# A change to a kernel

A Trainium2 kernel in raw Bass for eight cores. Each change is traced through the code before it is run; then its result is given, and at the end why.

## The inputs

From the reference program:

~~~python
D_MODEL = 2048
BATCH = 2
SEQ = 4096
DEPTH = 4
DEC_BATCH = 8
DEC_SEQ = 16
PAST_LEN = 4096
CHUNK = 64
CONV_DIM = D_MODEL // 4
CONV_WIDTH = 31
SWA_HEAD_DIM = 64
SWA_DIM = D_MODEL // 2
SWA_HEADS = SWA_DIM // SWA_HEAD_DIM
SWA_KV_HEADS = 2
SWA_GROUP = SWA_HEADS // SWA_KV_HEADS
SWA_KV_DIM = SWA_KV_HEADS * SWA_HEAD_DIM
WINDOW = 128
WIN_CHUNKS = WINDOW // CHUNK
MEM_TOKENS = 256
MEM_HEADS = 4
MEM_DIM = D_MODEL // 4
MEM_HEAD_DIM = MEM_DIM // MEM_HEADS
MIX_DIM = CONV_DIM + SWA_DIM + MEM_DIM
NUM_BUCKETS = 32
MAX_DISTANCE = 128
EPS = 1e-6
NEG_INF = -1e30
SWA_SCALE = SWA_HEAD_DIM ** -0.5
MEM_SCALE = MEM_HEAD_DIM ** -0.5
IN_SPLITS = (CONV_DIM, CONV_DIM, CONV_DIM, SWA_DIM, SWA_KV_DIM, SWA_KV_DIM, SWA_DIM, MEM_DIM, MEM_DIM)
IN_DIM = sum(IN_SPLITS)
def setup_inputs(seed: int = 0) -> dict:
    key = jax.random.key(seed)
    ks = jax.random.split(key, 24)
    f32 = jnp.float32
    n = lambda k, s: jax.random.normal(k, s, f32)
    n_win = min(WINDOW, PAST_LEN)
    return {
        "x_prompt": n(ks[0], (BATCH, SEQ, D_MODEL)),
        "x_sample": n(ks[1], (DEC_BATCH, DEC_SEQ, D_MODEL)),
        "mem_prompt": n(ks[2], (BATCH, MEM_TOKENS, D_MODEL)),
        "cache_swa_k": n(ks[3], (DEPTH, DEC_BATCH, n_win, SWA_KV_HEADS, SWA_HEAD_DIM)),
        "cache_swa_v": n(ks[4], (DEPTH, DEC_BATCH, n_win, SWA_KV_HEADS, SWA_HEAD_DIM)),
        "cache_conv": 0.5 * n(ks[5], (DEPTH, DEC_BATCH, CONV_WIDTH - 1, CONV_DIM)),
        "cache_mem_k": n(ks[6], (DEPTH, DEC_BATCH, MEM_TOKENS, MEM_HEADS, MEM_HEAD_DIM)),
        "cache_mem_v": n(ks[7], (DEPTH, DEC_BATCH, MEM_TOKENS, MEM_HEADS, MEM_HEAD_DIM)),
        "norm_g": 1.0 + 0.02 * n(ks[8], (DEPTH, D_MODEL)),
        "w_in": n(ks[9], (DEPTH, D_MODEL, IN_DIM)) * D_MODEL ** -0.5,
        "conv_w": n(ks[10], (DEPTH, CONV_WIDTH, CONV_DIM)) * CONV_WIDTH ** -0.5,
        "conv_b": 0.02 * n(ks[11], (DEPTH, CONV_DIM)),
        "conv_ln_g": 1.0 + 0.02 * n(ks[12], (DEPTH, CONV_DIM)),
        "conv_ln_b": 0.02 * n(ks[13], (DEPTH, CONV_DIM)),
        "w_pw": n(ks[14], (DEPTH, CONV_DIM, CONV_DIM)) * CONV_DIM ** -0.5,
        "b_pw": 0.02 * n(ks[15], (DEPTH, CONV_DIM)),
        "swa_sinks": n(ks[16], (DEPTH, SWA_HEADS)),
        "mem_norm_g": 1.0 + 0.02 * n(ks[17], (DEPTH, D_MODEL)),
        "w_mem_kv": n(ks[18], (DEPTH, D_MODEL, 2 * MEM_DIM)) * D_MODEL ** -0.5,
        "rel_bias": 0.5 * n(ks[19], (NUM_BUCKETS, SWA_HEADS)),
        "w_out": n(ks[20], (DEPTH, MIX_DIM, D_MODEL)) * MIX_DIM ** -0.5,
        "final_norm_g": 1.0 + 0.02 * n(ks[21], (D_MODEL,)),
    }
~~~

## The kernel

This version passes the check below. Parts that the changes do not touch are left out, as marked.

~~~python
import numpy as np
from contextlib import ExitStack
import concourse.bass as bass
import concourse.mybir as mybir
from concourse.bass_utils import run_bass_kernel_spmd
F32 = mybir.dt.float32
BF16 = mybir.dt.bfloat16
U8 = mybir.dt.uint8
ALU = mybir.AluOpType
AF = mybir.ActivationFunctionType
AX = mybir.AxisListType
L = 4
D = 2048
KC = 16
TW = 1536
TWS = TW + 16
NCH = 38
NPAR = 172
EPS = 1e-6
NEG = -1e30
NSLOT = 6
def prepare(x_prompt, x_sample, mem_prompt, cache_swa_k, cache_swa_v, cache_conv, cache_mem_k,
# ... lines 23 to 60 left out
    def pc(v, n):
        return np.asarray(v, np.float32).reshape(n, 128).T
# ... lines 63 to 75 left out
    def t5_np(rel):
        half, exact = 16, 8
        side = np.where(rel > 0, half, 0)
        n = np.abs(rel)
        nf = np.maximum(n, 1).astype(np.float32)
        large = exact + (np.log(nf / np.float32(exact)) / np.float32(np.log(128 / 8)) * np.float32(half - exact)).astype(np.int32)
        large = np.minimum(large, half - 1)
        return side + np.where(n < exact, n, large)
# ... lines 84 to 127 left out
def kernel(**inputs):
    in_maps = prepare(**inputs)
    nc = build_program()
    res = run_bass_kernel_spmd(nc, in_maps, core_ids=list(range(8)))
    return assemble(res.results)
# ... lines 133 to 159 left out
def main_start(l):
    return 128 * (l + 1)
def thirds(t0, parts):
    n = (TW - t0) // 64
    out = []
    for i in range(parts):
        k = n // parts + (1 if i < n % parts else 0)
        out.append((t0, 64 * k + (16 if i == parts - 1 else 0)))
        t0 += 64 * k
    return out
def main_tiles(l):
    return thirds(main_start(l), 3)
def key_tiles(l):
    return thirds(128 * l, 4 if l == 0 else 3)
def glu_tiles(l):
    t = main_tiles(l)
    if l == 0:
        return [(96, 512), (608, 480), (1088, 464)]
    return [(t[0][0] - 32, t[0][1] + 32)] + t[1:]
def value_groups(l):
    j = list(range(l, 12)) + ["s"]
    return [j[i:i + 4] for i in range(0, len(j), 4)]
def tiles_of(l, m):
    return glu_tiles(l) if m < 8 else main_tiles(l)
def kind_of(m):
    return "val" if m < 4 else "glu" if m < 8 else "gate" if m < 12 or 22 <= m < 30 or m >= 34 else "q" if m < 22 else "cq"
def gate_slot(m):
    return m - 8 if m < 12 else m - 18 if m < 30 else m - 22
def swa_items(l):
    return [(c, half) for c in range(2 * (l + 1), 24) for half in range(2)] + [("s", 0)]
def mem_items(l):
    return list(range(l + 1, 12)) + ["s"]
def unit(m, i):
    return ("in", m, i)
def out_units():
    return [(m, i) for m in range(12) for i in range(3)] + [(m, i) for i in range(3) for m in range(12, 16)]
def plan(l):
# ... lines 197 to 233 left out
    for u in range(12):
# ... lines 235 to 242 left out
        if u < nb:
            st.append(("mnrm", u))
        if i == 0 and c < 3:
            st.append(("dg", c + 1))
        if u < nb:
# ... lines 248 to 265 left out
PLAN = [(l,) + s for l in range(L) for s in plan(l)]
# ... lines 267 to 281 left out
def final_key(s):
    l, kind = s[0], s[1]
    return ("mv", l, 1) if kind == "mv" else (kind, l) + s[2:]
def ring_table():
    order, last = [], {}
    for n, s in enumerate(PLAN):
        for b in blocks_of(s):
            if b not in last:
                order.append(b)
            last[b] = n
    return order, {k: (i % NSLOT, i // NSLOT) for i, k in enumerate(order)}, last
def attention_numbers():
    no = {}
    for s in PLAN:
        if s[1] in ("qk", "mqk"):
            no[(s[1], s[0], s[2])] = len(no)
    return no
ATT = attention_numbers()
# ... lines 300 to 303 left out
    def take(key, bank):
        table[key] = (bank, held[bank])
        held[bank] += 1
    def rotate(key, name, banks):
        take(key, banks[rr[name] % len(banks)])
        rr[name] += 1
# ... lines 310 to 343 left out
def th_table():
    no, end = {}, []
    for s in PLAN:
        l, kind = s[0], s[1]
        if kind == "in" and kind_of(s[2]) == "glu":
            no[s] = len(end)
            end.append(("in", l, s[2] - 4, s[3]))
        elif kind == "in" and kind_of(s[2]) == "gate":
            no[s] = len(end)
            end.append(("in", l, s[2], s[3]))
# ... lines 354 to 358 left out
NORM_ORDER = list(range(12)) + ["s"]
def place(parts, limit):
    off, out = 0, {}
    for name, shape, dt in parts:
        nb = int(np.prod(shape[1:])) * (2 if dt == BF16 else 4)
        off = (off + 63) // 64 * 64
        out[name] = (off, nb, shape, dt)
        off += nb
    assert off <= limit, (off, limit)
    return out
RQ, RU, RD, RK, RP = 22784, 12416, 15872, 6208, 10240
PARTS = {
# ... lines 371 to 375 left out
    "u": place([("uT", [128, 4, TWS], BF16)], RU),
    "xo": place([("xo%d" % i, [128, 512], F32) for i in range(6)], RU),
    "xn1": place([("xn", [128, KC, 128], F32)], RU),
    "swa": place([("bias", [128, 8, 192], F32), ("bias_s", [128, 2, 144], F32), ("sx0", [128, 4, 193], F32),
# ... lines 380 to 391 left out
NXO = 6
NTH = 2
def build_program():
    nc = bass.Bass("TRN2", target_bir_lowering=False)
    with ExitStack() as es:
        build_body(nc, es)
    mybir.codegen_inst_isa_subclasses(nc)
    return nc
def build_body(nc, es):
    def din(name, shape):
        return nc.dram_tensor(name, list(shape), F32, kind="ExternalInput").ap()
    def dout(name, shape):
        return nc.dram_tensor(name, list(shape), F32, kind="ExternalOutput").ap()
# ... lines 405 to 415 left out
    xscr = nc.dram_tensor("xscr", [128, KC, TWS], F32).ap()
    def sb(name, shape, dt):
        return es.enter_context(nc.sbuf_tensor(name, list(shape), dt))
# ... lines 419 to 422 left out
    ru = sb("ru", [128, RU], U8)
# ... lines 424 to 457 left out
    psb = [es.enter_context(nc.psum_tensor("ps%d" % i, [128, 512], F32)) for i in range(8)]
    def carve(region, part, name):
        off, nb, shape, dt = PARTS[part][name]
        ap = region[:, off:off + nb].bitcast(dt)
        return ap.rearrange("p (a b) -> p a b", a=shape[1]) if len(shape) == 3 else ap
# ... lines 463 to 475 left out
    sqt = [carve(rp, "sqt", "sqt%d" % i) for i in range(2)]
    xo = [carve(ru, "xo", "xo%d" % i) for i in range(NXO)]
    xn = [carve(rd, "xn0", "xn"), carve(ru, "xn1", "xn"), carve(rp, "xn2", "xn")]
    sqn = carve(rd, "xn0", "sq")
# ... lines 480 to 491 left out
    def memnT(l):
        return memnT0 if l == 0 else memnT_later
    def mst(target, k):
        return mst_first[k % 2] if target == 0 else mst_later[k % 2]
    def acc(l):
        return acc_f if l + 1 == L else acc_l
    def xfin(m):
        return xf_lo[:, m, :] if m < 12 else xf_hi[:, m - 12, :]
    sem = lambda name: es.enter_context(nc.semaphore(name))
# ... lines 501 to 516 left out
    lnr_set = sem("lnr_set"); cen_set = sem("cen_set"); cvn_set = sem("cvn_set"); hpar_set = sem("hpar_set"); pw_done = sem("pw_done")
    xo_land = [sem("xo_land%d" % i) for i in range(NXO)]
    xo_st = [sem("xo_st%d" % i) for i in range(NXO)]
    xo_got = sem("xo_got"); sq_add = sem("sq_add"); rstd_set = sem("rstd_set"); h_scaled = sem("h_scaled")
    y_set = sem("y_set"); y_st = sem("y_st")
# ... lines 522 to 532 left out
    for s in PLAN:
        for k in [s] if s[1] == "in" and kind_of(s[2]) == "gate" else [s + (c,) for c in range(4)] if s[1] == "lnb" else []:
            th_count[k] = len(th_count) + 1
    def wait_full(e, key):
        b, k = bank[key]
        e.wait_ge(ps_full[b], k + 1)
        return psb[b]
    def wait_freed(e, key):
        b, k = bank[key]
        e.wait_ge(ps_free[b], k + 1)
    def freed(key):
        return ps_free[bank[key][0]]
    def scaled_tiles(l, upto):
        return 3 * (l - 1) + sum(1 for t0, n in key_tiles(l) if t0 < upto)
    def swa_first(l):
        return ATT[("qk", l, 0)]
    def swa_keys(l, a):
        c = swa_items(l)[a][0]
        t = c // 2
        return (t - 1, t, 0) if c % 2 == 0 else (t, t - 1, 64)
    def pv_wait(e, no):
        l, kind, a = ATT_ITEMS[no]
        if kind == "mqk":
            wait_full(e, ("mo", l, a))
        else:
            c, half = swa_items(l)[a]
            if c != "s" and half == 0:
                e.wait_ge(pv_half, half_no[(l, c)] + 1)
            else:
                wait_full(e, ("o", l, c))
    ATT_ITEMS = [(k[1], k[0], k[2]) for k in ATT]
    half_no = {k: i for i, k in enumerate((l, c) for l in range(L) for c in range(2 * (l + 1), 24))}
    exp_no = {no: i for i, no in enumerate(exp_order)}
    def exp_count(no):
        return exp_no[no] + 1
    with nc.Block() as block:
        @block.gpsimd
        def _(e):
            def fetch(n):
# ... lines 572 to 574 left out
                if n >= NSLOT:
                    old = ring_order[n - NSLOT]
                    if old[0] == "mv" and old[2] < 3:
                        e.wait_ge(mv_part, 3 * old[1] + old[2] + 1)
                    else:
# ... lines 580 to 583 left out
            def caches(l):
                e.dma_start(out=ksT[:, 0:128], in_=ckT_d[l]).then_inc(cache_land, 16)
                e.dma_start(out=cvb[:], in_=cv_d[l]).then_inc(cache_land, 16)
                e.dma_start(out=cmkb[:], in_=cmkT_d[l]).then_inc(cache_land, 16)
                e.dma_start(out=cmvb[:], in_=cmv_d[l]).then_inc(cache_land, 16)
                e.dma_start(out=wpw[:], in_=w_pw_d[l].rearrange("p (m f) -> p m f", m=4)).then_inc(cache_land, 16)
# ... lines 590 to 597 left out
            for i, s in enumerate(PLAN):
                l, kind = s[0], s[1]
                if kind == "out" and s[2] > 0:
                    m, t = s[2], s[3]
                    t0, n = main_tiles(l)[t]
# ... lines 603 to 606 left out
                        e.wait_ge(sq_add, add_no[(l, m - 1, t)] + 1)
                    e.tensor_tensor(out=acc(l)[:, a0:a0 + n], in0=acc(l)[:, a0:a0 + n], in1=sqt[r % 2][:, 0:n], op=ALU.add).then_inc(sq_add, 1)
                elif kind == "in" and s == (0, "in", 14, 2):
                    caches(0)
                elif kind == "pw" and s[2] == 2 and l + 1 < L:
                    wait_full(e, ("pw", l, 2, 3))
                    caches(l + 1)
                for n in after.get(i, ()):
                    fetch(n)
        @block.sync
        def _(e):
            e.dma_start(out=par[0][:], in_=params_d[0]).then_inc(par_land, 16)
            def load_norm(j):
                k = NORM_ORDER.index(j)
                if k >= 3:
                    e.wait_ge(norm_done, k - 2)
                if j == "s":
                    e.dma_start(out=xn[k % 3][:, :, 0:16], in_=xT_d[:, :, TW:TWS]).then_inc(xn_land[k % 3], 16)
                else:
                    e.dma_start(out=xn[k % 3], in_=xT_d[:, :, j * 128:(j + 1) * 128]).then_inc(xn_land[k % 3], 16)
            def load_mem(s):
                k = mst_no[s]
                q = s[2]
                if k >= 2:
                    p = mst_order[k - 2]
                    if p[1] == "msq":
                        e.wait_ge(msq_set, p[2] + 1)
                    else:
                        e.wait_ge(mem_set, 4 * p[3] + p[2] + 1)
                target = 0 if s[1] == "msq" else s[3]
                e.dma_start(out=mst(target, k), in_=memT_d[:, 4 * q:4 * q + 4, :]).then_inc(mst_land[k % 2], 16)
            def stored(l):
                for i in range(NXO):
                    n = sum(1 for k in range(len(xo_order)) if k % NXO == i and xo_order[k][0] < l)
                    if n:
                        e.wait_ge(xo_st[i], 16 * n)
            def load_xo(k):
                l, m, i = xo_order[k]
                t0, n = main_tiles(l)[i]
                if k >= NXO and xo_order[k - NXO][0] + 1 < L:
                    e.wait_ge(xo_st[k % NXO], 16 * (k // NXO))
                    e.wait_ge(xo_got, k - NXO + 1)
                elif k >= NXO:
                    wait_freed(e, ("out",) + xo_order[k - NXO])
                src = xT_d if l == 0 else xscr
                e.dma_start(out=xo[k % NXO][:, 0:n], in_=src[:, m, t0:t0 + n]).then_inc(xo_land[k % NXO], 16)
            load_norm(0)
            load_norm(1)
            load_norm(2)
            e.dma_start(out=snk[:], in_=sinks_d.rearrange("l p c -> p l c")).then_inc(const_land, 16)
            e.dma_start(out=fpar[:], in_=fparams_d).then_inc(const_land, 16)
            for j in NORM_ORDER[3:]:
                load_norm(j)
            for s in PLAN:
                l, kind = s[0], s[1]
                if kind in ("msq", "mem"):
                    if mst_no[s] == 0:
                        load_mem(mst_order[0])
                    if mst_no[s] + 1 < len(mst_order):
                        t = mst_order[mst_no[s] + 1]
                        if not (t[1] == "mem" and t[2] == 0 and t[3] > 0):
                            load_mem(t)
                elif kind == "mk" and s[2] == 0:
                    e.dma_start(out=cc32[:], in_=ccT_d[l]).then_inc(cc_land, 16)
                    e.dma_start(out=ocs_o[l][:, :, 0:14], in_=ccT_d[l][:, :, 16:30]).then_inc(cache_st, 16)
                    e.dma_start(out=oks_o[l][:, 0:112], in_=ckT_d[l][:, 16:128]).then_inc(cache_st, 16)
                    e.dma_start(out=ovs_o[l][0:112, :], in_=cv_d[l][16:128, :]).then_inc(cache_st, 16)
                    if l + 1 < L:
                        e.dma_start(out=par[(l + 1) % 2][:], in_=params_d[l + 1]).then_inc(par_land, 16)
                elif kind == "mv":
                    for h in range(4):
                        wait_freed(e, ("mk", l, h))
                        e.dma_start(out=omk_o[l][:, h, :], in_=kvs[h % 2][:, 0:256]).then_inc(kv_st[h % 2], 16)
                    for mt in range(2):
                        wait_freed(e, ("mv", l, mt))
                        e.dma_start(out=omv_o[l][:, mt, :], in_=kvs[mt][:, :]).then_inc(kv_st[mt], 16)
                    if l == 0:
                        e.wait_ge(norm_done, len(NORM_ORDER))
                    else:
                        e.wait_ge(h_scaled, 3 * l)
                    e.wait_ge(kvb_set, 6 * (l + 1))
                    e.wait_ge(kv_st[0], 48 * (l + 1))
                    e.wait_ge(kv_st[1], 48 * (l + 1))
                    e.dma_start(out=bias.rearrange("p a b -> p (a b)"), in_=bias_d).then_inc(bias_land, 16)
                    e.dma_start(out=bias_s.rearrange("p a b -> p (a b)"), in_=bias_s_d).then_inc(bias_land, 16)
                elif kind == "key" and s[2] == len(key_tiles(l)) - 1:
                    wait_freed(e, ("key", l, s[2]))
                    e.dma_start(out=okp_o[l], in_=k32[:, 0:128]).then_inc(key_st, 16)
                    e.dma_start(out=oks_o[l][:, 112:128], in_=k32[:, 128:144]).then_inc(key_st, 16)
                elif kind == "in" and s[2] == 14 and s[3] == 2:
                    wait_freed(e, ("vtok", l, len(value_groups(l)) - 1))
                    e.dma_start(out=ovp_o[l], in_=v32).then_inc(key_st, 16)
                    e.dma_start(out=ovs_o[l][112:128, :], in_=vs32[:]).then_inc(key_st, 16)
                elif kind == "conv" and s[2:] == (0, 1):
                    e.wait_ge(u_scaled, l + 1)
                    e.dma_start(out=ocp_o[l], in_=u32[:, :, 0:30]).then_inc(conv_st, 16)
                    e.dma_start(out=ocs_o[l][:, :, 14:30], in_=u32[:, :, 30:46]).then_inc(conv_st, 16)
                elif kind == "pw" and s[2] == 0:
                    wait_full(e, ("conv", l, 3, 2))
                    stored(l)
                    for k in range(48 * l, 48 * l + 5):
                        load_xo(k)
                elif kind == "out":
                    m, i = s[2], s[3]
                    k = xo_no[(l, m, i)]
                    t0, n = main_tiles(l)[i]
                    if l + 1 < L:
                        wait_freed(e, ("out", l, m, i))
                        e.dma_start(out=xscr[:, m, t0:t0 + n], in_=xo[k % NXO][:, 0:n]).then_inc(xo_st[k % NXO], 16)
                    if k + 5 < 48 * (l + 1):
                        load_xo(k + 5)
                    if k == 48 * l + 2 and l + 1 < L:
                        e.wait_ge(ln_out, 12 * (l + 1))
                        load_mem((l, "mem", 0, l + 1))
                elif kind == "y":
                    m = s[2]
                    e.wait_ge(y_set, m + 2)
                    e.dma_start(out=yT_o[:, m, :], in_=xfin(m)).then_inc(y_st, 16)
                    if m == 0:
                        e.dma_start(out=ysT_o, in_=xsf).then_inc(y_st, 16)
            e.wait_ge(y_st, 16 * (KC + 1))
            e.wait_ge(kv_st[0], 48 * L)
            e.wait_ge(kv_st[1], 48 * L)
            e.wait_ge(conv_st, 32 * L)
            e.wait_ge(key_st, 64 * L)
            e.wait_ge(cache_st, 48 * L)
            stored(L - 1)
        @block.tensor
        def _(e):
            def begin(key):
                b, k = bank[key]
                if k:
                    e.wait_ge(ps_free[b], k)
                return psb[b]
            def full(key):
                return ps_full[bank[key][0]]
            def weights(b):
                s, k = slot[b]
                e.wait_ge(w_land[s], 16 * (k + 1))
                return ring[s]
            e.wait_ge(ones_set, 1)
            e.wait_ge(cast_land, 32)
            for s in PLAN:
                l, kind = s[0], s[1]
                if kind == "norm":
                    j = s[2]
                    n = 16 if j == "s" else 128
                    e.wait_ge(norm_sq, NORM_ORDER.index(j) + 1)
                    ps = begin(("norm", l, j))
                    for c in range(KC):
                        mm = e.matmul(ps[:, 0:n], lhsT=onesD[:], rhs=sqn[:, c, 0:n], start=(c == 0), stop=(c == KC - 1))
                    mm.then_inc(full(("norm", l, j)), 1)
                elif kind == "msq":
                    q = s[2]
                    e.wait_ge(msq_set, q + 1)
                    if q == 0:
                        begin(("msq", l))
                    ps = psb[bank[("msq", l)][0]]
                    for c in range(4):
                        mm = e.matmul(ps[:, 0:256], lhsT=onesD[:], rhs=sqm[:, c, :], start=(q == 0 and c == 0), stop=(q == 3 and c == 3))
                    if q == 3:
                        mm.then_inc(full(("msq", l)), 1)
                    else:
                        mm.then_inc(msq_mm, 1)
                elif kind == "mk":
                    w = weights(("mk", l, s[2]))
                    e.wait_ge(mem_set, 4 * (l + 1))
                    ps = begin(("mk", l, s[2]))
                    for kc in range(KC):
                        mm = e.matmul(ps[:, 0:256], lhsT=w[:, kc * 128:(kc + 1) * 128], rhs=memnT(l)[:, kc, :], start=(kc == 0), stop=(kc == KC - 1))
                    mm.then_inc(full(("mk", l, s[2])), 1)
                elif kind == "mv":
                    ps = [begin(("mv", l, mt)) for mt in range(2)]
                    for b in range(4):
                        w = weights(("mv", l, b))
                        for k in range(4):
                            kc = 4 * b + k
                            for mt in range(2):
                                mm = e.matmul(ps[mt][:, :], lhsT=memnT(l)[:, kc, mt * 128:(mt + 1) * 128], rhs=w[:, k * 512:(k + 1) * 512],
                                              start=(kc == 0), stop=(kc == KC - 1))
                                if kc == KC - 1:
                                    mm.then_inc(full(("mv", l, mt)), 1)
                        if b < 3:
                            mm.then_inc(mv_part, 1)
                elif kind == "key":
                    i = s[2]
                    t0, n = key_tiles(l)[i]
                    w = weights(("in", l, 12))
                    if l == 0:
                        e.wait_ge(norm_done, min((t0 + n + 127) // 128, 13))
                    else:
                        e.wait_ge(h_scaled, scaled_tiles(l, t0 + n))
                    ps = begin(("key", l, i))
                    for kc in range(KC):
                        mm = e.matmul(ps[:, 0:n], lhsT=w[:, kc * 128:(kc + 1) * 128], rhs=hT[:, kc, t0:t0 + n], start=(kc == 0), stop=(kc == KC - 1))
                    mm.then_inc(full(("key", l, i)), 1)
                elif kind == "vtok":
                    g = value_groups(l)[s[2]]
                    w = weights(("in", l, 13))
                    if l == 0:
                        e.wait_ge(norm_done, 13 if g[-1] == "s" else g[-1] + 1)
                    else:
                        e.wait_ge(h_scaled, scaled_tiles(l, TWS if g[-1] == "s" else 128 * g[-1] + 128))
                    ps = begin(("vtok", l, s[2]))
                    for x, j in enumerate(g):
                        t0, n = (TW, 16) if j == "s" else (128 * j, 128)
                        for kc in range(KC):
                            mm = e.matmul(ps[0:n, x * 128:(x + 1) * 128], lhsT=hT[:, kc, t0:t0 + n], rhs=w[:, kc * 128:(kc + 1) * 128],
                                          start=(kc == 0), stop=(kc == KC - 1))
                    mm.then_inc(full(("vtok", l, s[2])), 1)
                elif kind == "in":
# ... lines 818 to 938 left out
                elif kind == "conv":
                    c, i = s[2], s[3]
                    t0, n = main_tiles(l)[i]
                    if c == 0 and i == 0:
                        wait_freed(e, ("in", l, 3, 2))
                    if i == 0:
# ... lines 945 to 969 left out
                elif kind == "pw":
                    i = s[2]
                    n = main_tiles(l)[i][1]
                    e.wait_ge(ln_out, 12 * l + 4 * i + 4)
                    if l == 0 and i == 0:
                        e.wait_ge(cache_land, 80)
                    for m in range(4):
# ... lines 977 to 980 left out
                elif kind == "out":
                    m, i = s[2], s[3]
                    t0, n = main_tiles(l)[i]
                    w = weights(("wo", l, m))
                    if m == 0 and i == 0:
                        wait_freed(e, ("o", l, "s"))
                        wait_freed(e, ("mo", l, len(mem_items(l)) - 1))
                    ps = begin(("out", l, m, i))
                    for x, kc in enumerate(list(range(4, KC)) + list(range(4))):
                        if kc == 0 and m == 0:
                            e.wait_ge(pw_done, 12 * l + 4 * i + 4)
                        mm = e.matmul(ps[:, 0:n], lhsT=w[:, kc * 128:(kc + 1) * 128], rhs=gy[:, kc, t0 - 128:t0 - 128 + n], start=(x == 0), stop=(x == KC - 1))
                    mm.then_inc(full(("out", l, m, i)), 1)
                elif kind in ("rstd", "fin"):
                    i = s[2]
                    p = l - 1 if kind == "rstd" and i == 2 else l
                    t0, n = main_tiles(p)[i]
                    a0 = t0 - main_start(p)
# ... lines 999 to 1002 left out
        def _(e):
            def th_buffer(no):
                if no >= NTH:
                    old = th_end[no - NTH]
                    if old[0] == "ln":
                        e.wait_ge(ln_out, 12 * old[1] + 4 * old[2] + old[3] + 1)
                    else:
                        wait_freed(e, old)
                return th[no % NTH]
            for s in PLAN:
                l, kind = s[0], s[1]
                P_ = par[l % 2]
# ... lines 1015 to 1069 left out
                elif kind == "vtok":
# ... lines 1071 to 1073 left out
                    whole = [j for j in g if j != "s"]
                    if l > 0 and g[-1] == "s":
                        e.wait_ge(key_st, 64 * l)
                    if 11 in whole:
# ... lines 1078 to 1088 left out
                elif kind == "in":
# ... lines 1090 to 1105 left out
                    elif what == "glu":
                        x = th_buffer(th_no[s])
                        ps = wait_full(e, key)
                        e.activation(out=x[:, 0:n], in_=ps[:, 0:n], func=AF.Tanh, scale=0.5).then_inc(freed(key), 1)
                        if m == 4 and i == 0:
                            e.wait_ge(cc_land, 16 * (l + 1))
                            e.activation(out=usT[:, :, 0:30], in_=cc32[:, :, :], func=AF.Copy, scale=2.0).then_inc(us_old, 1)
# ... lines 1113 to 1128 left out
                        wait_freed(e, ("qk", l, s[2], kv))
                        if c == "s":
                            mm = e.activation(out=pb[no % 3][:, kv, 0:145], in_=sx[s[2] % 2][:, kv, 0:145], func=AF.Exp, scale=-1.0,
                                              bias=nm[no % 2][:, kv:kv + 1], accum_out=den[no % 2][:, kv:kv + 1])
                        else:
                            for p in range(2):
                                x = kv * 2 + p
                                mm = e.activation(out=pb[no % 3][:, x, 0:193], in_=sx[s[2] % 2][:, x, 0:193], func=AF.Exp, scale=-1.0,
                                                  bias=nm[no % 2][:, x:x + 1], accum_out=den[no % 2][:, x:x + 1])
                    mm.then_inc(p_exp, 1)
                elif kind in ("tp", "mtp"):
                    a = s[2]
                    no = ATT[("qk" if kind == "tp" else "mqk", l, a)]
                    key = ("t", no)
                    ps = wait_full(e, key)[:, :].bitcast(BF16)
                    if no >= 2:
                        pv_wait(e, no - 2)
                    x = pt[no % 2]
                    if kind == "mtp":
                        n = 16 if mem_items(l)[a] == "s" else 128
                        e.activation(out=x[:, 0:8 * n], in_=ps[:, 0:8 * n], func=AF.Copy).then_inc(freed(key), 1)
                    elif swa_items(l)[a][0] == "s":
                        e.activation(out=x[:, 0:256], in_=ps[:, 0:256], func=AF.Copy)
                        e.activation(out=x[0:16, 512:768], in_=ps[0:16, 512:768], func=AF.Copy).then_inc(freed(key), 1)
                    else:
                        o = swa_keys(l, a)[2]
                        e.activation(out=x[:, 0:512], in_=ps[:, 0:512], func=AF.Copy)
                        e.activation(out=x[o:o + 64, 512:1024], in_=ps[o:o + 64, 512:1024], func=AF.Copy).then_inc(freed(key), 1)
                elif kind == "mqk":
                    no = ATT[("mqk", l, s[2])]
                    n = 16 if mem_items(l)[s[2]] == "s" else 128
                    if no >= 3:
                        wait_full(e, ("t", no - 3))
                    if no >= 2:
                        e.wait_ge(p_nrm, no - 1)
                    for hp in range(2):
                        key = ("mqk", l, s[2], hp)
                        ps = wait_full(e, key)
                        e.wait_ge(nm_set, 2 * mem_no[(l, s[2])] + hp + 1)
                        for h in (2 * hp, 2 * hp + 1):
                            mm = e.activation(out=pb[no % 3][0:n, h, :], in_=ps[0:n, (h % 2) * 256:(h % 2) * 256 + 256], func=AF.Exp,
                                              bias=nm[no % 2][0:n, h:h + 1], accum_out=den[no % 2][0:n, h:h + 1])
                        mm.then_inc(freed(key), 1)
                elif kind == "conv":
                    c, i = s[2], s[3]
                    t0, n = main_tiles(l)[i]
                    key = ("conv", l, c, i)
                    ps = wait_full(e, key)
                    e.activation(out=cvo[:, c, t0 - 128:t0 - 128 + n], in_=ps[:, 0:n], func=AF.Identity, bias=P_[:, 32 + c:33 + c], scale=0.5).then_inc(freed(key), 1)
                elif kind == "lna":
                    i = s[2]
                    t0, n = main_tiles(l)[i]
                    wait_freed(e, ("conv", l, 3, i))
                    if i > 0:
                        wait_full(e, ("sq", l, i - 1))
                    e.activation(out=sqb[:, :, 0:n], in_=cvo[:, :, t0 - 128:t0 - 128 + n], func=AF.Square).then_inc(sqb_set, 1)
                    ps = wait_full(e, ("mean", l, i))
                    e.activation(out=mean[i % 2][:, 0:n], in_=ps[:, 0:n], func=AF.Copy).then_inc(freed(("mean", l, i)), 1)
                elif kind == "lnb":
                    i = s[2]
                    t0, n = main_tiles(l)[i]
                    wait_freed(e, ("sq", l, i))
                    e.activation(out=var[:, 0:n], in_=var[:, 0:n], func=AF.Ln).then_inc(lnv_set, 1)
                    e.wait_ge(lnv_set, 3 * l + i + 1)
                    e.activation(out=var[:, 0:n], in_=var[:, 0:n], func=AF.Exp, scale=-0.5).then_inc(lnr_set, 1)
                    e.wait_ge(hpar_set, l + 1)
                    e.wait_ge(cvn_set, 3 * l + i + 1)
                    for c in range(4):
                        x = th_buffer(th_no[s + (c,)])
                        z = cvo[:, c, t0 - 128:t0 - 128 + n]
                        e.activation(out=x[:, 0:n], in_=z, func=AF.Tanh, scale=hpar[:, c:c + 1], bias=hpar[:, 4 + c:5 + c])
                        e.activation(out=z, in_=z, func=AF.Identity, scale=P_[:, 36 + c:37 + c], bias=P_[:, 40 + c:41 + c]).then_inc(th_set, 1)
                elif kind == "pw":
                    i = s[2]
                    n = main_tiles(l)[i][1]
                    for m in range(4):
                        key = ("pw", l, i, m)
                        k = 12 * l + 4 * i + m
                        ps = wait_full(e, key)
                        if k >= 2:
                            e.wait_ge(pw_done, k - 1)
                        e.activation(out=sqt[k % 2][:, 0:n], in_=ps[:, 0:n], func=AF.Identity, scale=0.25, bias=hpar[:, 8 + m:9 + m]).then_inc(freed(key), 1)
                elif kind == "out":
                    m, i = s[2], s[3]
                    t0, n = main_tiles(l)[i]
                    a0 = t0 - main_start(l)
                    key = ("out", l, m, i)
                    k = xo_no[(l, m, i)]
                    wait_freed(e, key)
                    if l + 1 < L:
                        x = xo[k % NXO]
                        e.wait_ge(par_land, 16 * (l + 2))
                        e.activation(out=hT[:, m, t0:t0 + n], in_=x[:, 0:n], func=AF.Copy, scale=par[(l + 1) % 2][:, m:m + 1])
                    if m > 0:
                        r = add_no[(l, m, i)]
                        if r >= 2:
                            e.wait_ge(sq_add, r - 1)
                    dst = acc(l)[:, a0:a0 + n] if m == 0 else sqt[r % 2][:, 0:n]
                    if l + 1 < L:
                        e.activation(out=dst, in_=x[:, 0:n], func=AF.Square).then_inc(xo_got, 1)
                    else:
                        np_ = n - 16 if i == 2 else n
                        mm = e.activation(out=dst[:, 0:np_], in_=xfin(m)[:, t0 - 512:t0 - 512 + np_], func=AF.Square)
                        if i == 2:
                            mm = e.activation(out=dst[:, np_:n], in_=xsf[:, m, :], func=AF.Square)
                        mm.then_inc(xo_got, 1)
                elif kind in ("rstd", "fin"):
                    i = s[2]
                    p = l - 1 if kind == "rstd" and i == 2 else l
                    t0, n = main_tiles(p)[i]
                    a0 = t0 - main_start(p)
                    key = (kind, l, i)
                    ps = wait_full(e, key)
                    e.activation(out=rst[:, a0:a0 + n], in_=ps[:, 0:n], func=AF.Ln, bias=EPS).then_inc(freed(key), 1)
                    wait_freed(e, key)
                    e.activation(out=rst[:, a0:a0 + n], in_=rst[:, a0:a0 + n], func=AF.Exp, scale=-0.5).then_inc(rstd_set, 1)
        @block.vector
        def _(e):
            e.memset(onesr[:], 1.0)
            e.memset(onesdiv[:], 1.0 / 512)
            e.memset(onesD[:], 1.0 / 2048)
            e.memset(onesD32[:], 1.0 / 2048).then_inc(ones_set, 1)
            e.wait_ge(const_land, 32)
            e.tensor_scalar(out=nsink[:], in0=snk[:], scalar1=-1.0, scalar2=None, op0=ALU.mult).then_inc(nsink_set, 1)
            e.wait_ge(nsink_set, 1)
            for s in PLAN:
                l, kind = s[0], s[1]
                P_ = par[l % 2]
                if kind == "norm":
                    j = s[2]
                    k = NORM_ORDER.index(j)
                    t0, n = (TW, 16) if j == "s" else (128 * j, 128)
                    e.wait_ge(par_land, 16)
                    e.wait_ge(xn_land[k % 3], 16 * (k // 3 + 1))
                    e.wait_ge(norm_rs, k + 1)
                    for c in range(KC):
                        mm = e.scalar_tensor_tensor(out=hT[:, c, t0:t0 + n], in0=xn[k % 3][:, c, 0:n], scalar=P_[:, c:c + 1], in1=rs[:, 0:n], op0=ALU.mult, op1=ALU.mult)
                    mm.then_inc(norm_done, 1)
                elif kind == "mem":
                    q, target, k = s[2], s[3], mst_no[s]
                    e.wait_ge(par_land, 16 * (target + 1))
                    e.wait_ge(mst_land[k % 2], 16 * (k // 2 + 1))
                    e.wait_ge(memr_set, 1)
                    for c in range(4):
                        mm = e.scalar_tensor_tensor(out=memnT(target)[:, 4 * q + c, :], in0=mst(target, k)[:, c, :], scalar=par[target % 2][:, 16 + 4 * q + c:17 + 4 * q + c],
                                                    in1=memr[:], op0=ALU.mult, op1=ALU.mult)
                    mm.then_inc(mem_set, 1)
                elif kind == "mk":
                    h = s[2]
                    wait_freed(e, ("mk", l, h))
                    e.tensor_copy(out=mkT[:, h, :], in_=kvs[h % 2][:, 0:256]).then_inc(kvb_set, 1)
                elif kind == "mv":
                    for mt in range(2):
                        wait_freed(e, ("mv", l, mt))
                        e.tensor_copy(out=mvb[:, mt, :], in_=kvs[mt][:, :]).then_inc(kvb_set, 1)
                    e.wait_ge(par_land, 16 * (l + 1))
                    e.tensor_scalar(out=hpar[:], in0=P_[:, 36:48], scalar1=0.5, scalar2=None, op0=ALU.mult).then_inc(hpar_set, 1)
                elif kind == "in":
                    m, i = s[2], s[3]
                    t0, n = tiles_of(l, m)[i]
                    key = ("in", l, m, i)
                    what = kind_of(m)
                    if what == "val":
                        g = (l, "in", m + 4, i)
                        x = th[th_no[g] % NTH]
                        wait_freed(e, ("in", l, m + 4, i))
                        ps = wait_full(e, key)
                        if i == 2:
                            if m == 0:
                                e.wait_ge(key_st, 64 * (l + 1))
                            e.scalar_tensor_tensor(out=u2[:, m, :], in0=x[:, n - 46:n], scalar=1.0, in1=ps[:, n - 46:n], op0=ALU.add, op1=ALU.mult).then_inc(u_set, 1)
                        e.scalar_tensor_tensor(out=uT[:, m, t0:t0 + n], in0=x[:, 0:n], scalar=1.0, in1=ps[:, 0:n], op0=ALU.add, op1=ALU.mult).then_inc(freed(key), 1)
                        if m == 3 and i == 2:
                            e.wait_ge(u_set, 4 * l + 4)
                            e.tensor_scalar(out=u32[:], in0=u2[:], scalar1=0.5, scalar2=None, op0=ALU.mult).then_inc(u_scaled, 1)
                            e.tensor_copy(out=usT[:, :, 30:46], in_=u2[:, :, 30:46]).then_inc(us_new, 1)
                    elif what == "gate":
                        x = th[th_no[s] % NTH]
                        e.wait_ge(th_set, th_count[s])
                        ps = wait_full(e, key)
                        e.scalar_tensor_tensor(out=gy[:, gate_slot(m), t0 - 128:t0 - 128 + n], in0=x[:, 0:n], scalar=1.0, in1=ps[:, 0:n],
                                               op0=ALU.add, op1=ALU.mult).then_inc(freed(key), 1)
                elif kind == "qk":
                    no = ATT[("qk", l, s[2])]
                    c, half = swa_items(l)[s[2]]
                    x = sx[s[2] % 2]
                    if s[2] >= 2:
                        e.wait_ge(p_exp, exp_count(no - 2))
                    if s[2] == 0:
                        e.wait_ge(bias_land, 32 * (l + 1))
                        for h in range(2):
                            mm = e.tensor_copy(out=sx[h][:, :, 192:193], in_=nsink[:, l, 4 * h:4 * h + 4].unsqueeze(2))
                        mm.then_inc(sink_col, 1)
                    if c == "s":
                        e.tensor_copy(out=x[:, 0:2, 144:145], in_=nsink[:, l, 8:10].unsqueeze(2)).then_inc(sink_col, 1)
                    for kv in range(2):
                        key = ("qk", l, s[2], kv)
                        ps = wait_full(e, key)
                        if c == "s":
                            e.tensor_tensor_reduce(out=x[:, kv, 0:144], in0=ps[:, 0:144], in1=bias_s[:, kv, :], scale=-1.0, scalar=nsink[:, l, 8 + kv:9 + kv],
                                                   op0=ALU.add, op1=ALU.min, accum_out=nm[no % 2][:, kv:kv + 1]).then_inc(freed(key), 1)
                        else:
                            for p in range(2):
                                y = half * 4 + kv * 2 + p
                                mm = e.tensor_tensor_reduce(out=x[:, kv * 2 + p, 0:192], in0=ps[:, p * 256:p * 256 + 192], in1=bias[:, y, :], scale=-1.0,
                                                            scalar=nsink[:, l, y:y + 1], op0=ALU.add, op1=ALU.min,
                                                            accum_out=nm[no % 2][:, kv * 2 + p:kv * 2 + p + 1])
                            mm.then_inc(freed(key), 1)
                elif kind == "nrm":
                    no = ATT[("qk", l, s[2])]
                    c = swa_items(l)[s[2]][0]
                    k, w = (2, 144) if c == "s" else (4, 192)
                    e.wait_ge(p_exp, exp_count(no))
                    e.reciprocal(out=rden[no % 2][:, 0:k], in_=den[no % 2][:, 0:k]).then_inc(r_set, 1)
                    e.wait_ge(r_set, no + 1)
                    for x in range(k):
                        p = pb[no % 3][:, x, 0:w]
                        mm = e.tensor_scalar(out=p, in0=p, scalar1=rden[no % 2][:, x:x + 1], scalar2=0.5, op0=ALU.mult, op1=ALU.mult)
                    mm.then_inc(p_nrm, 1)
                elif kind == "pv":
                    c, half = swa_items(l)[s[2]]
                    if c == "s" or half == 1:
                        key = ("o", l, c)
                        if s[2] == 1:
                            wait_freed(e, ("in", l, 29, 2))
                        ps = wait_full(e, key)
                        t, n = (1408, 16) if c == "s" else (64 * c - 128, 64)
                        gd = gy[:, 4:12, t:t + n]
                        e.tensor_tensor(out=gd, in0=ps[:, 0:8 * n].rearrange("p (g i) -> p g i", g=8), in1=gd, op=ALU.mult).then_inc(freed(key), 1)
                elif kind == "mqk":
                    no = ATT[("mqk", l, s[2])]
                    n = 16 if mem_items(l)[s[2]] == "s" else 128
                    for hp in range(2):
                        ps = wait_full(e, ("mqk", l, s[2], hp))
                        e.tensor_reduce(out=nm[no % 2][0:n, 2 * hp:2 * hp + 2], in_=ps[0:n, :].rearrange("p (h m) -> p h m", h=2), axis=AX.X, op=ALU.max,
                                        negate=True).then_inc(nm_set, 1)
                elif kind == "mnrm":
                    no = ATT[("mqk", l, s[2])]
                    n = 16 if mem_items(l)[s[2]] == "s" else 128
                    wait_freed(e, ("mqk", l, s[2], 0))
                    wait_freed(e, ("mqk", l, s[2], 1))
                    e.reciprocal(out=rden[no % 2][0:n, :], in_=den[no % 2][0:n, :]).then_inc(r_set, 1)
                    e.wait_ge(r_set, no + 1)
                    for h in range(4):
                        p = pb[no % 3][0:n, h, :]
                        mm = e.tensor_scalar(out=p, in0=p, scalar1=rden[no % 2][0:n, h:h + 1], scalar2=0.5, op0=ALU.mult, op1=ALU.mult)
                    mm.then_inc(p_nrm, 1)
                elif kind == "mpv":
                    key = ("mo", l, s[2])
                    j = mem_items(l)[s[2]]
                    t, n = (1408, 16) if j == "s" else (128 * j - 128, 128)
                    if s[2] == 0:
                        wait_freed(e, ("in", l, 37, 2))
                    ps = wait_full(e, key)
                    gd = gy[:, 12:16, t:t + n]
                    e.tensor_tensor(out=gd, in0=ps[:, 0:4 * n].rearrange("p (h i) -> p h i", h=4), in1=gd, op=ALU.mult).then_inc(freed(key), 1)
                elif kind == "dg":
                    c = s[2]
                    if c == 0:
                        e.wait_ge(p_exp, exp_count(ATT[("qk", l, len(swa_items(l)) - 1)]))
                        e.wait_ge(par_land, 16 * (l + 1))
                        e.wait_ge(cast_land, 32)
                    if c >= 2:
                        wait_full(e, ("conv", l, c - 2, 2))
                    e.tensor_tensor(out=dgs[c % 2], in0=identb[:].unsqueeze(1).to_broadcast([128, 31, 128]),
                                    in1=P_[:, 48 + c * 31:48 + (c + 1) * 31].unsqueeze(2).to_broadcast([128, 31, 128]), op=ALU.mult).then_inc(dg_set, 1)
                elif kind == "lna":
                    i = s[2]
# ... lines 1397 to 1435 left out
                elif kind == "out":
# ... lines 1437 to 1439 left out
                    key = ("out", l, m, i)
                    x = xo[k % NXO]
                    ps = wait_full(e, key)
                    e.wait_ge(xo_land[k % NXO], 16 * (k // NXO + 1))
                    if l + 1 < L:
                        e.tensor_tensor(out=x[:, 0:n], in0=ps[:, 0:n], in1=x[:, 0:n], op=ALU.add).then_inc(freed(key), 1)
# ... lines 1446 to 1470 left out
~~~

## The check

Each version is built for the chip and then run in the instruction-level simulator with its race detector on. The run must end, and the outputs must be finite and agree with the reference within bounds. A version can fail by a data race, a semaphore race, a deadlock, NaN or inf, wrong values, a read of memory that it has not written, or a refusal by the build. The simulator fills memory that was never written with NaN and refuses most reads of bytes that still belong to an earlier tile.

## Change 1, to the kernel above

~~~diff
--- before.py
+++ after.py
@@ -704,17 +704,14 @@
                 elif kind == "pw" and s[2] == 0:
                     wait_full(e, ("conv", l, 3, 2))
                     stored(l)
-                    for k in range(48 * l, 48 * l + 5):
+                    for k in range(48 * l, 48 * l + 4):
                         load_xo(k)
                 elif kind == "out":
                     m, i = s[2], s[3]
                     k = xo_no[(l, m, i)]
                     t0, n = main_tiles(l)[i]
-                    if l + 1 < L:
-                        wait_freed(e, ("out", l, m, i))
-                        e.dma_start(out=xscr[:, m, t0:t0 + n], in_=xo[k % NXO][:, 0:n]).then_inc(xo_st[k % NXO], 16)
-                    if k + 5 < 48 * (l + 1):
-                        load_xo(k + 5)
+                    if k + 4 < 48 * (l + 1):
+                        load_xo(k + 4)
                     if k == 48 * l + 2 and l + 1 < L:
                         e.wait_ge(ln_out, 12 * (l + 1))
                         load_mem((l, "mem", 0, l + 1))
@@ -1226,6 +1223,7 @@
                     dst = acc(l)[:, a0:a0 + n] if m == 0 else sqt[r % 2][:, 0:n]
                     if l + 1 < L:
                         e.activation(out=dst, in_=x[:, 0:n], func=AF.Square).then_inc(xo_got, 1)
+                        e.dma_start(out=xscr[:, m, t0:t0 + n], in_=x[:, 0:n]).then_inc(xo_st[k % NXO], 16)
                     else:
                         np_ = n - 16 if i == 2 else n
                         mm = e.activation(out=dst[:, 0:np_], in_=xfin(m)[:, t0 - 512:t0 - 512 + np_], func=AF.Square)
@@ -1293,6 +1291,9 @@
                         x = th[th_no[g] % NTH]
                         wait_freed(e, ("in", l, m + 4, i))
                         ps = wait_full(e, key)
+                        if m == 0 and i == 0 and l > 0:
+                            for b in range(NXO):
+                                e.wait_ge(xo_st[b], 16 * sum(1 for k in range(48 * l) if k % NXO == b))
                         if i == 2:
                             if m == 0:
                                 e.wait_ge(key_st, 64 * (l + 1))
~~~

### Trace

1. The hunks, in the diff's order.
 a. Sync, `pw` step: the first loads go from five to four (`48*l` to `48*l+3`), into `xo[0..3]`.
 b. Sync, `out` step: `wait_freed(e, ("out", l, m, i))` and the store to `xscr` go. The lookahead becomes `load_xo(k + 4)`.
 c. Scalar, `out` step, `l + 1 < L`: after Square, a `dma_start` from `x` to `xscr` increments `xo_st[k % NXO]` by 16.
 d. Vector, `val` with m = 0, i = 0, l > 0: six waits on `xo_st[b]` before the write of `uT`.

2. Coverage of loads. Layer 0 loads k = 0..3 at `pw`, then out step 0 loads 4, step 1 loads 5, step 2 loads 6 and step 43 loads 47. Steps 44..47 fail `k + 4 < 48`. Layer 1 starts with 48..51 and its step 48 loads 52. Every k is loaded once, before the vector's `xo_land[k % NXO]` wait of `16 * (k // NXO + 1)`. The numbers fit.

3. Slot reuse. Step 2 calls `load_xo(6)`, slot 0. It waits for `xo_st[0] >= 16` and `xo_got >= 1`: the store of k = 0 has landed and scalar's Square of k = 0 has finished. Step 20 loads 24, slot 0, and waits for 64, the four stores of 0, 6, 12, 18, and for `xo_got >= 19`. Both readers of a slot, the activations and the store, are finished before the overwrite.

4. Can layer 3 lose this? For k = 144..149 the previous user lies in layer 2, so `xo_st` is waited for at 384, for example 16*24 for k = 144. From k = 150 the branch is `wait_freed(e, ("out",) + xo_order[k - NXO])`, unchanged and explicit. The removed line stood under `l + 1 < L`, so layer 3's sync had no such wait before either.

5. Does the moved store read finished data? Vector writes `x` with `tensor_tensor(...).then_inc(freed(key), 1)`. Scalar runs `wait_freed(e, key)` before its Copy, Square and `dma_start`. Copy and Square only read `x`, so the DMA need not wait for them: nothing in the scalar stream changes these bytes. Both sides are F32, so the HWDGE path has no cast, and the Trainium skill's DMA page counts a DMA issued from ACT as HWDGE.

6. Is `xscr` ordered? In layers 1 and 2 the load of (m, tile) reads the `xscr` range that the store of the same k writes. The load has landed before vector passes `xo_land`, and the store comes behind vector's increment. Loads of the next layer follow `stored(l)`, which waits for 16 times all earlier uses of each slot: 128 in layer 1, 256 in layer 2, 384 in layer 3. Write after write across layers passes through the same wait. No order between the sync and scalar DMA queues is needed.

7. Is `xo_st` a semaphore race? Two stores in flight on one slot would allow partial sums to mix; the Trainium skill's DMA page warns of that. The next store on slot b needs a `load_xo` that itself waited for the previous store's full count. At a layer's start `stored(l)` does it. One in-flight store per semaphore, and all increments come from scalar.

8. Hunk d: `uT` and `xo` are both carved from `ru`, so layer l's first `uT` write could land on a store of layer l-1 still reading. Sync DMAs no longer follow those stores on one queue, so an explicit wait matters here. Per slot the count is 8l: 128 for l = 1, 256 for l = 2, 384 for l = 3, equal to the stores issued through layer l-1. Layer l's own stores come after the layer's conv, so the value cannot be passed by a partial later store. The `val` write of m = 0, i = 0 must be vector's first `uT` write of the layer; the plan's unit order is left out, but the neighbouring `if m == 0: e.wait_ge(key_st, ...)` treats m = 0 as the first of the tile in the same way.

9. Can hunk d or sync hang? Scalar's `out` of layer l-1 waits on vector's `out` of that layer, which vector has finished. Sync's `load_xo(k + 4)` needs the store of k - 2, whose load was issued at step k - 6 or at `pw`. In layer 0 the loads 4 and 5 wait for nothing. No cycle appears.

10. What went away with the sync `wait_freed`? At k = 48l + 2 sync runs `load_mem((l, "mem", 0, l + 1))`. Previously it followed vector's `out` of (0, 2); now it follows the store of k = 48l (through `load_xo(48l + 6)`), then `e.wait_ge(ln_out, 12 * (l + 1))`. Could `mst_later` overlap something that is still read? Its placement is left out. Everything up to the last layer-norm output is closed by `ln_out`. The `pw` matmuls lie ahead of the first out matmul if the plan lists them first, and the Trainium skill's TensorE page has matmuls complete in program order, so the store of k = 48l covers them. `sqt`, `acc` and `gy` stay live in the out phase in the former code too, so they cannot be the overlap.

11. Other sync DMAs that now run earlier.
 - `cc32` and `par[(l + 1) % 2]` at `mk` 0 replace data last used in layer l-1 before its outs. Sync has by then waited for the store of k = 48l - 7 and, through `xo_got`, for scalar's Square of that k, which comes behind those uses on scalar, and this Square transitively covers vector's.
 - `bias` waits for `h_scaled >= 3 * l` itself, and the `kvs` stores wait for `mk` and `mv` to be freed.
 - Later `mem` loads follow the first one in sync order and wait for `mem_set`.

12. End of the run. `stored(L - 1)` waits for 384 on each of six semaphores, 24 stores each, 144 in all, matching three layers of 48. Layer 3 stores nothing.

13. Forecast. The riskiest new access is the scalar-queued store still reading `xo` while vector writes `uT` in the next layer; the added `e.wait_ge(xo_st[b], ...)` closes it with the full count. Slot reuse, `xscr` and the semaphores are closed by waits that count landed stores. What remains is the earlier `load_mem`, whose overlap rests on unprinted placements but has its own `ln_out` wait. A pass is expected.

Verdict before the run: it passes the check (chance of passing: 83 in 100).

### Result

The version passed the check. It also gave the right result on a Trainium2 chip.

## Why change 1 passed

A near version failed with a data race:

~~~text
RaceCondition: Single-core race (core 0)
WRITE(ru) without proper synchronization with prior op READ(ru) that updates xo_st0 to 128, but this WRITE only waited on xo_st0 >= 112. The prior op is SDMA packets on HWDGE queue of Activation (qActDynamicHW) engines 0,1,2,3,4,5,6,7,8,9,10,11,12,13,14,15 (#42 on engine 0).
Prior Instruction I-23783 : ACT DMACopy out=[dt.float32@xscr_set+22368:[[24832, 128], [1, 448]]] in=[dt.float32@ru_set:[[3104, 128], [1, 448]]] queue=qActDynamicHW mode=Copy oob_is_err=True cce_op=AluOpType.bypass single_packet=False ant_dge_precooked=True  update:S[xo_st0]+=16
[cut]
~~~

From that version to this one:

~~~diff
--- before.py
+++ after.py
@@ -1292,4 +1292,7 @@
                         wait_freed(e, ("in", l, m + 4, i))
                         ps = wait_full(e, key)
+                        if m == 0 and i == 0 and l > 0:
+                            for b in range(NXO):
+                                e.wait_ge(xo_st[b], 16 * sum(1 for k in range(48 * l) if k % NXO == b))
                         if i == 2:
                             if m == 0:
~~~

In layer l > 0 the first write of `uT` reuses `ru`, where layer l-1's output stores read `xo`. Those stores now run on the Activation queue. The added waits in vector's `val` step require, per slot, 16 for each store of k < 48*l: 128 for l = 1.

The near version differs only by lacking them. Its message fits: `xscr` offset 22368 is 14*1552 + 640, width 448, so the prior read is the store of k = 42 (m = 14, i = 1) from `xo[0]`, the eighth store on slot 0, raising `xo_st0` to 128. The largest earlier wait was `load_xo(42)`'s `16 * (k // NXO)` = 112, reached through `xo_land`. The cut message does not name the writer. The added waits stand directly before vector's first `val` writes of the layer and are the only lines that differ, so their clearing the race points to the `uT` write.

The deciding rule, from the message and code, is that a completed Square does not show that the DMA's read is finished: the writer must wait for the store's full count, or for that of a later DMA on the same queue that runs on the same engines. In the kernel before the change, sync issued the stores. Protection likely came from a later DMA on the same queue that vector waited for, since the DMA page says an earlier descriptor has then finished reading on that engine. The exact wait cannot be pinned with `plan` left out.

For loads up to k = 149, `xo_st` and `xo_got` keep slot reuse right; from k = 150, in layer 3, the unchanged `wait_freed` does.

The trace in hindsight. The forecast was right. Step 8 decided it: it named the `uT` over `xo` overlap in `ru`, and closed it with the six `xo_st` waits, which the near version shows are needed.

Recounted: 64 and 19 for `load_xo(24)`, 384 for k = 144, 128/256/384 for `stored`, 144 stores in all.

Step 8 rested on the left-out plan for which `uT` write comes first; step 10 on the unprinted placement of `mst_later` and on the plan placing `pw` before `out`. The pass settles both doubts for the simulator on this build; the chip run shows only that its result was right. Step 11's claim about last uses of `cc32` and `par` also partly rests on omitted lines.

To carry over. When a store moves to another engine's DMA queue, list each later writer of its source bytes, in every part that shares the region, and check that each waits for the full count of the last store; in this case `load_xo(42)`'s wait stopped one store short, at 112 of 128.
